# A change to a kernel

A Trainium2 kernel in raw Bass. Each change is traced through the code before it is run; then its result is given, and at the end why.

## The inputs

From the reference program:

~~~python
D_MODEL = 1024
BATCH = 1
SEQ = 1024
DEPTH = 1
DEC_BATCH = 1
DEC_SEQ = 64
PAST_LEN = 2048
CHUNK = 64
D_MIX = D_MODEL
POOL_WIDTH = D_MIX // 2
POOL_WINDOWS = (2, 4, 8, 16)
N_POOL_GROUPS = len(POOL_WINDOWS)
POOL_GROUP_W = POOL_WIDTH // N_POOL_GROUPS
POOL_HIST = max(POOL_WINDOWS) - 1
HEAD_DIM = 64
N_HEADS = (D_MIX - POOL_WIDTH) // HEAD_DIM
N_KV_HEADS = 2
GQ = N_HEADS // N_KV_HEADS
ATTN_WIDTH = N_HEADS * HEAD_DIM
KV_WIDTH = N_KV_HEADS * HEAD_DIM
IN_WIDTH = POOL_WIDTH + ATTN_WIDTH + 2 * KV_WIDTH
WINDOW = 128
PREV_CHUNKS = WINDOW // CHUNK
N_EXPERTS = 64
TOP_K = 6
N_EXPERT_GROUPS = 8
TOPK_GROUPS = 4
D_EXPERT = 256
D_SHARED = 256
ROUTED_SCALE = 2.5
EXPERT_BLOCK = 128
NORM_EPS = 1e-6
kernel_name = 'streaming_pool_swa_sink_moe'
_drawn_inputs = setup_inputs
def setup_inputs(seed: int = 0) -> dict:
    key = jax.random.key(seed)
    ks = jax.random.split(key, 24)
    def nrm(k, shape, scale):
        return jax.random.normal(k, shape, jnp.float32) * scale
    kv_rows = min(WINDOW, PAST_LEN)
    return {
        'x_prompt': nrm(ks[0], (BATCH, SEQ, D_MODEL), 1.0),
        'x_sample': nrm(ks[1], (DEC_BATCH, DEC_SEQ, D_MODEL), 1.0),
        'c_prompt': nrm(ks[2], (BATCH, D_MODEL), 1.0),
        'c_sample': nrm(ks[3], (DEC_BATCH, D_MODEL), 1.0),
        'state_pool': nrm(ks[4], (DEPTH, DEC_BATCH, POOL_HIST, POOL_WIDTH), 1.0),
        'cache_k': nrm(ks[5], (DEPTH, DEC_BATCH, kv_rows, N_KV_HEADS, HEAD_DIM), 1.0),
        'cache_v': nrm(ks[6], (DEPTH, DEC_BATCH, kv_rows, N_KV_HEADS, HEAD_DIM), 1.0),
        'w_ada': nrm(ks[7], (DEPTH, D_MODEL, 6 * D_MODEL), 0.5 * D_MODEL ** -0.5),
        'b_ada': nrm(ks[8], (DEPTH, 6 * D_MODEL), 0.02),
        'norm_gains': 1.0 + nrm(ks[9], (DEPTH, 4, D_MODEL), 0.05),
        'w_in': nrm(ks[10], (DEPTH, D_MODEL, IN_WIDTH), D_MODEL ** -0.5),
        'w_pool': nrm(ks[11], (DEPTH, N_POOL_GROUPS, POOL_GROUP_W, POOL_GROUP_W), POOL_GROUP_W ** -0.5),
        'pool_scale': 1.0 + nrm(ks[12], (DEPTH, POOL_WIDTH), 0.05),
        'attn_sinks': nrm(ks[13], (DEPTH, N_HEADS), 0.5),
        'w_out': nrm(ks[14], (DEPTH, D_MIX, D_MODEL), D_MIX ** -0.5),
        'w_router': nrm(ks[15], (DEPTH, D_MODEL, N_EXPERTS), D_MODEL ** -0.5),
        'router_bias': nrm(ks[16], (DEPTH, N_EXPERTS), 0.01),
        'w_gate': nrm(ks[17], (DEPTH, N_EXPERTS, D_MODEL, D_EXPERT), D_MODEL ** -0.5),
        'w_up': nrm(ks[18], (DEPTH, N_EXPERTS, D_MODEL, D_EXPERT), D_MODEL ** -0.5),
        'w_down': nrm(ks[19], (DEPTH, N_EXPERTS, D_EXPERT, D_MODEL), D_EXPERT ** -0.5),
        'ws_gate': nrm(ks[20], (DEPTH, D_MODEL, D_SHARED), D_MODEL ** -0.5),
        'ws_up': nrm(ks[21], (DEPTH, D_MODEL, D_SHARED), D_MODEL ** -0.5),
        'ws_down': nrm(ks[22], (DEPTH, D_SHARED, D_MODEL), D_SHARED ** -0.5),
    }
def setup_inputs(seed=0):
    import zlib
    import numpy as np
    out = dict(_drawn_inputs(seed))
    spreads = {}
    factors = {'attn_sinks': 8.0}
    for name, (base, spread) in spreads.items():
        noise = np.random.default_rng([zlib.crc32(name.encode()), seed]).standard_normal(out[name].shape)
        drawn = base * np.exp(spread * noise) if base else spread * noise
        out[name] = __import__('jax').numpy.asarray(drawn.astype(out[name].dtype))
    for name, factor in factors.items():
        out[name] = (out[name] * factor).astype(out[name].dtype)
    return out
~~~

## The kernel

This version passes the check below. Parts that the changes do not touch are left out, as marked.

~~~python
from contextlib import ExitStack
import concourse.bass as bass
from concourse import mybir
F32 = mybir.dt.float32
F32R = mybir.dt.float32r
BF16 = mybir.dt.bfloat16
I32 = mybir.dt.int32
U32 = mybir.dt.uint32
ALU = mybir.AluOpType
ACT = mybir.ActivationFunctionType
AX = mybir.AxisListType
P = 128
D = 1024
KD = D // P
SEQ, DEC = 1024, 64
N = SEQ + DEC
NT = -(-N // P)
ROWS = [min(P, N - P * t) for t in range(NT)]
CHUNK = 64
PW = 512
WINDOWS = (2, 4, 8, 16)
NG = len(WINDOWS)
HIST = max(WINDOWS) - 1
HD = 64
NJ = 4
KV = 128
WIN = 128
INW = PW + 512 + 2 * KV
NE, TOPK, EG, TOPG = 64, 6, 8, 4
DE = 256
KF = DE // P
SCALE_R = 2.5
EPS = 1e-6
MAX_TILES = -(-(N * TOPK + NE * P) // P)
GROUPS, GROUP = 7, 8
AHEAD = 3
assert NE - 1 + GROUPS * GROUP >= MAX_TILES and GROUP % 2 == 0 and NE % 2 == 0
TAB = NE + GROUPS * GROUP + AHEAD
RING = 4
HIS = 2
SBUF_AT = 16512
PIECES = 4
WSLOT = KD * 2 * DE + KF * D
UL = HIST + SEQ + HIST + DEC
US = HIST + SEQ
KL = SEQ + WIN + DEC
BLOCKS = [(0, 512), (512, 512), (1024, DEC)]
CHUNKS = [(0, 0, 64, "v", -1), (64, 0, 128, "v", 0)]
# ... lines 49 to 51 left out
def build(nc, x_prompt, x_sample, c_prompt, c_sample, state_pool, cache_k, cache_v, w_ada, b_ada,
# ... lines 53 to 55 left out
    with ExitStack() as ctx:
        def sb(name, shape, dt=F32):
            return ctx.enter_context(nc.sbuf_tensor(name, shape, dt))
        def sem(name):
            return ctx.enter_context(nc.semaphore(name))
        h2_rows = nc.dram_tensor("h2_rows", (N, D), F32, kind="Internal").ap()
        x1_rows = nc.dram_tensor("x1_rows", (N, D), F32, kind="Internal").ap()
        y_acc = nc.dram_tensor("y_acc", (N + P, D), F32, kind="Internal").ap()
        BIG, TR, XS, RW = RING * WSLOT, KD * N, NT * D, 4 * 2 * D
# ... lines 65 to 69 left out
        def f32r_at(name, where, n):
            return nc.alloc_sbuf_tensor_at(name, [P, n], F32R, offset=SBUF_AT + 4 * where)
# ... lines 72 to 74 left out
        MAT = KD * DE
# ... lines 76 to 80 left out
        mods = sb("mods", [P, 2 * KD, 2])
        a1 = sb("a1", [P, KD, 2])
# ... lines 83 to 113 left out
        hT = tr[:, :].rearrange("p (k n) -> p k n", k=KD)
        def tr_at(at, n):
            return tr[:, at:at + n]
# ... lines 117 to 121 left out
        def f32r_tiles(name, where, k):
            return f32r_at(name, where, k * P)[:, :].rearrange("p (k n) -> p k n", k=k)
        xTh, xTl = f32r_tiles("xTh", BIG + 6 * D, KD), f32r_tiles("xTl", BIG + 7 * D, KD)
        aTh, aTl = f32r_tiles("aTh", BIG + 8 * D, KF), f32r_tiles("aTl", BIG + 5 * D + 2 * DE, KF)
        def at(a, n):
            return big[:, a:a + n]
# ... lines 128 to 150 left out
        def g_buf(n):
            at_g[0] += n
            assert at_g[0] <= WSLOT - 2 * D
            return at(at_g[0] - n, n)
# ... lines 155 to 157 left out
        def x1_t(t):
            return at(WSLOT + D * t, D)
        def y_t(t):
            return at((3 * WSLOT + D * t) % BIG, D)
        def xf(t):
            return xs[:, WSLOT + D * (t % 3):WSLOT + D * (t % 3 + 1)]
# ... lines 164 to 168 left out
        def s_buf(n):
            at_s[0] += n
            assert at_s[0] <= NT * D
            return xs[:, at_s[0] - n:at_s[0]]
# ... lines 173 to 188 left out
        def h_buf(n):
            at_h[0] += n
            assert at_h[0] <= 3 * 2 * D
            return hb[:, at_h[0] - n:at_h[0]]
# ... lines 193 to 200 left out
        def small_g(n, k=NT):
            return g_buf(n * k).rearrange("p (t n) -> p t n", t=k)
# ... lines 203 to 208 left out
        ps = ctx.enter_context(nc.psum_tensor("ps", [P, 8, 512], F32))
        def bank(b):
            return ps[:, b, :]
        def pair(b):
            return ps[:, b:b + 2, :].rearrange("p b n -> p (b n)")
        const_pool = sem("const_pool")
# ... lines 215 to 228 left out
        ada_mm = sem("ada_mm")
        mods_s = sem("mods_s")
        row_mm = sem("row_mm")
        row_s = sem("row_s")
        dchain = sem("dchain")
        achain = sem("achain")
        pchain = sem("pchain")
        ss_s = sem("ss_s")
        ms_s = sem("ms_s")
        sq_s = sem("sq_s")
        rstd_s = sem("rstd_s")
        xn_s = sem("xn_s")
        ht_mm = sem("ht_mm")
        ht_s = sem("ht_s")
        misc_mm = sem("misc_mm")
        misc_ev = sem("misc_ev")
        uz_s = sem("uz_s")
        proj_mm = sem("proj_mm")
        ev_s = sem("ev_s")
        outs_mm = sem("outs_mm")
        outs_ev = sem("outs_ev")
        stored = sem("stored")
        outs_st = sem("outs_st")
        pool_st = sem("pool_st")
# ... lines 253 to 265 left out
        pv_mm = sem("pv_mm")
        o_s = sem("o_s")
# ... lines 268 to 297 left out
        shy_st = [sem(f"shy_st{b}") for b in range(2)]
# ... lines 299 to 325 left out
        added = sem("added")
# ... lines 327 to 332 left out
        def chained(eng, s):
            n = [0]
            def link(ins):
                n[0] += 1
                ins.then_inc(s, 1)
                eng.wait_ge(s, n[0])
            return link
        def rows_of(prompt, sample, t):
            return prompt[0, P * t:P * (t + 1), :] if t < SEQ // P else sample[0, :, :]
# ... lines 342 to 349 left out
        N_U = len(groups)
        for g in range(3):
            groups.append(("v", g, 0, 0))
        N_V = len(groups)
# ... lines 354 to 356 left out
        N_PROJ = len(groups)
# ... lines 358 to 360 left out
        VECS = [(2, 0, 1), (3, 2, None), (4, 1, 2), (5, 3, 3)]
        LAST_U = N_V + 10
        ROWS_AT = [6, N_U, N_V + 3, N_V + 9]
        def evac_group(eng, n, kind, c, a, n_):
            src = bank(n % 4)
            def copy(out, in_):
                return eng.activation(out, in_, ACT.Copy)
            if kind == "v":
                if c < 2:
                    return copy(vt[:, 4 * c:4 * c + 4, :], src.rearrange("p (t n) -> p t n", t=4))
                return copy(vt[0:DEC, 9, :], src[0:DEC, 0:KV])
            if kind == "pool":
                out, sc = hT[:, c, a:a + n_], colv[:, 96 + c:97 + c]
                return eng.activation(out, src[:, 0:n_], ACT.Copy, scale=sc)
            if c < NG:
                to = HIST + a if a < SEQ else US + HIST
                return copy(u[:, c, to:to + n_], src[:, 0:n_])
            if c < 8:
                return copy(q[:, c - 4, a:a + n_], src[:, 0:n_])
            to = a if a < SEQ else SEQ + WIN
            return copy(kT[:, to:to + n_], src[:, 0:n_])
        NCH = len(CHUNKS)
        def raw_of(e, m):
            return raw[m][:, bass.ds(((e + 1) & (RING - 1)) * WSLOT, MAT)]
        def lo_of(e, m, n=1):
            return lor[:, bass.ds(((e + 1) & (RING - 1)) * WSLOT + m * MAT, n * MAT)]
        def hi_of(e, m, n=1):
            if m == 2:
                return hi_dn[:, bass.ds((e & (HIS - 1)) * WSLOT, MAT)]
            return hi_gu[:, bass.ds((e & (HIS - 1)) * WSLOT + m * MAT, n * MAT)]
        def split_rest(eng, e, m):
            return eng.tensor_tensor(lo_of(e, m), raw_of(e, m), hi_of(e, m).bitcast(F32), ALU.subtract)
        def raw_at(m, s):
            return raw[m][:, s * WSLOT:s * WSLOT + MAT]
        def sh_raw(m):
            return raw_at(m, 3)
        def sh_lo(m):
            return lor[:, 3 * WSLOT + m * MAT:3 * WSLOT + (m + 1) * MAT]
        def sh_hi(m):
            return hi_dn[:, 0:MAT] if m == 2 else hi_gu[:, m * MAT:(m + 1) * MAT]
        def tiles(eng, tile, last):
            with eng.Fori(0, NE // 2 - 1) as p:
                tile(p * 2 + 1, 1)
                tile(p * 2 + 2, 0)
            with eng.Fori(0, GROUPS) as g:
                with eng.If(g * GROUP + (NE - 1) <= last):
                    with eng.Fori(0, GROUP // 2) as p:
                        for odd in (1, 0):
                            i = g * GROUP + p * 2 + (NE - odd)
                            with eng.If(i <= last):
                                tile(i, odd)
        def last_tile(eng, last, step):
            for odd in range(2):
                with eng.If((last & 1) == odd):
                    step(last, odd)
        block = ctx.enter_context(nc.Block())
        @block.sync
        def _(sp):
# ... lines 419 to 431 left out
            for t in range(6, NT):
                sp.wait_ge(ht_mm, t - 5)
                sp.dma_start(xb[t - 6][0:ROWS[t], :], rows_of(x_prompt, x_sample, t)).then_inc(x_in[t], 16)
            sp.dma_start(wpool, w_pool[0].rearrange("g c d -> c g d")).then_inc(wpool_s, 16)
# ... lines 436 to 452 left out
            sp.wait_ge(proj_mm, N_PROJ)
            sp.dma_start(wo[:, 0:NG, :], w_out[0, 0:PW].rearrange("(k p) n -> p k n", p=P)).then_inc(w_out_s, 16)
            for h in range(2):
                src = w_out[0, PW + 256 * h:PW + 256 * (h + 1)].rearrange("(j d) n -> d j n", d=HD)
                sp.dma_start(wo[64 * h:64 * h + 64, NG:NG + NJ, :], src).then_inc(w_out_s, 16)
            def load_gate_up(g, s):
                for m, v in enumerate((gate_v, up_v)):
                    src = v.rearrange("(g s) p n -> s g p n", s=RING)[s, bass.ds(g, 1)].rearrange("a p n -> (a p) n")
                    sp.dma_start(raw_at(m, (s + 1) % RING), src).then_inc(gu_slot[s], 16)
            def load_down(g, s):
                src = down_v.rearrange("(g s) p k n -> s g p k n", s=RING)[s, bass.ds(g, 1)].rearrange("a p k n -> (a p) k n")
                sp.dma_start(raw_at(2, (s + 1) % RING).rearrange("p (k n) -> p k n", k=KF), src).then_inc(dn_slot[s], 16)
            def load_expert(g, s):
                load_gate_up(g, s)
                load_down(g, s)
            sp.wait_ge(pv_mm, NCH)
            sp.wait_ge(outs_st, 64)
            for t in range(3):
# ... lines 471 to 491 left out
            for t in range(NT):
                sp.wait_ge(shy_s, t + 1)
                sp.dma_start(y_acc[P * t:P * t + ROWS[t], :], shy[t % 2][0:ROWS[t], :]).then_inc(shy_st[t % 2], 16)
                if t in (4, 5):
                    sp.wait_ge(gu_slot[t - 4], 32)
# ... lines 497 to 499 left out
            for b in range(2):
                sp.wait_ge(shy_st[b], 16 * ((NT + 1 - b) // 2))
            sp.wait_ge(shd_mm, NT)
            sp.wait_ge(tables, 1)
# ... lines 504 to 536 left out
            last = sp.value_load(lasti[0:1, NE - 1:NE], min_val=NE - 1, max_val=MAX_TILES - 1)
            sp.wait_ge(added, 16 * (last + 3))
            for t in range(NT):
                sp.dma_start(y_t(t)[0:ROWS[t], :], y_acc[P * t:P * t + ROWS[t], :]).then_inc(y_in[t], 16)
# ... lines 541 to 546 left out
        def _(pool):
            link = chained(pool, pchain)
            pool.dma_start(sink[0:64, :], attn_sinks[0:1, 0:NJ].to_broadcast([64, NJ])).then_inc(misc_in, 16)
            pool.dma_start(sink[64:128, :], attn_sinks[0:1, NJ:2 * NJ].to_broadcast([64, NJ])).then_inc(misc_in, 16)
            pool.dma_start(rbias[:, :], router_bias[0:1, :].to_broadcast([P, NE])).then_inc(misc_in, 16)
            pool.dma_start(wrt[:, :, :].rearrange("p k n -> p (k n)"), w_router[0].rearrange("(p k) n -> p (k n)", k=KD)).then_inc(misc_in, 16)
# ... lines 553 to 556 left out
            for r in (0, P // 2):
                pool.dma_start(y_acc[N + r:N + r + P // 2, :], x_prompt[0, r:r + P // 2, :]).then_inc(added, 16)
            link(pool.memset(ident[:, :], 0.0))
            pool.affine_select(out=ident[:, :], in_=ident[:, :], compare_op=ALU.not_equal, fill=1.0, base=0,
# ... lines 561 to 586 left out
            for n, (qc, _, _, _, _) in enumerate(CHUNKS):
                if n >= 2:
                    pool.wait_ge(sc_mm, n - 1)
                for h in range(2):
                    r = slice(64 * h, 64 * h + 64)
                    pool.tensor_copy(qbd[n % 2][r, :, r], q[r, :, qc:qc + CHUNK]).then_inc(qbd_s, 1)
                    pool.wait_ge(qbd_s, 2 * n + h + 1)
            def rest(out, of, hi):
                return pool.tensor_tensor(out, of, hi.bitcast(F32), ALU.subtract)
            def sh_x(t):
                r = slice(0, ROWS[t])
                pool.wait_ge(xh_s, t + 1)
                rest(Xl[t % 2][:, :, r], hT[:, :, P * t:P * t + ROWS[t]], Xh[t % 2][:, :, r]).then_inc(xl_s, 1)
            for t in range(NT):
                r, c = slice(0, ROWS[t]), t // (SEQ // P)
# ... lines 602 to 616 left out
            def sh_act(t):
                r = slice(0, ROWS[t])
                pool.wait_ge(ath_s, t + 1)
                rest(aTsl[:, :, r], actTs[:, :, r], aTsh[:, :, r]).then_inc(sht_s, 1)
# ... lines 621 to 627 left out
                    pool.wait_ge(sht_mm, t)
                pool.tensor_tensor(acts[r, :], sgs[r, :], ups[r, :], ALU.mult).then_inc(sha_s, 1)
                if t + 2 < NT:
                    sh_x(t + 2)
            pool.wait_ge(xl_s, NT)
            for b in range(2):
                ins = pool.memset(xg[b], 0.0)
            ins.then_inc(uz_s, 1)
            sh_act(NT - 1)
            for b in range(2):
                pool.wait_ge(shy_st[b], 16 * ((NT + 1 - b) // 2))
            pool.wait_ge(added, 32)
            gather_bound, add_bound = pool.to_reg(N - 1), pool.to_reg(N + P - 1)
            def gather(i, b):
                pool.wait_ge(idx_s, i + 1)
                pool.sem_inc(pool_turn, 1)
                pool.indirect_dma_start(out=xg[b], out_offset=None, in_=h2_rows,
                                        in_offset=bass.IndirectOffsetOnAxis(ap=idxg[b][:, 0:1], axis=0),
                                        bounds_check=gather_bound, oob_is_err=False).then_inc(gathered[b], 16)
            def scatter_add(i, b):
                pool.wait_ge(added, 16 * (i + 2))
                pool.wait_ge(yw_s, i + 2)
                pool.sem_inc(pool_turn, 1)
                pool.indirect_dma_start(out=y_acc, out_offset=bass.IndirectOffsetOnAxis(ap=idxs[b][:, 0:1], axis=0),
                                        in_=yw[b], in_offset=None, bounds_check=add_bound,
                                        compute_op=ALU.add).then_inc(added, 16)
            def down_rest(e):
                pool.wait_ge(round_d, e + 1)
                split_rest(pool, e, 2).then_inc(lo_d, 1)
            pool.wait_ge(uz_s, 3)
            gather(0, 0)
            gather(1, 1)
            pool.wait_ge(xt_mm, 1)
            gather(2, 0)
            down_rest(0)
            pool.wait_ge(xt_mm, 2)
            gather(3, 1)
            pool.wait_ge(tables, 1)
            last = pool.value_load(lasti[0:1, NE - 1:NE], min_val=NE - 1, max_val=MAX_TILES - 1)
            def tile(i, odd):
                f = pool.value_load(ftab[0:1, bass.ds(i, 1)], min_val=0, max_val=2)
                e = pool.value_load(etab[0:1, bass.ds(i, 1)], min_val=0, max_val=NE - 1)
                with pool.If(f > 0):
                    down_rest(e)
                pool.wait_ge(xt_mm, i + 2)
                gather(i + AHEAD, 1 - odd)
                scatter_add(i - 1, 1 - odd)
# ... lines 675 to 677 left out
                r = slice(0, ROWS[t])
                pool.wait_ge(fin_g, t + 1)
                pool.tensor_tensor(x1_t(t)[r, :], x1_t(t)[r, :], y_t(t)[r, :], ALU.add).then_inc(fin_s[0], 1)
        @block.scalar
        def _(act):
            link = chained(act, achain)
            act.wait_ge(colv_s, 1)
            act.activation(sil[:, :, :].rearrange("p k c -> p c k"), colv[:, 80:96].rearrange("p (c k) -> p c k", c=2),
                           ACT.Silu).then_inc(sil_s, 1)
            act.wait_ge(ms_s, 1)
            for g in range(3):
                three = range(3 * g, 3 * g + 3)
                for t in three:
                    r = slice(0, ROWS[t])
                    act.wait_ge(x_in[t], 16)
                    ins = act.activation(pair(4)[r, :], xb[t % 6][r, :], ACT.Square, accum_out=ss[r, t:t + 1])
                    if t < 3 * g + 2:
                        link(ins)
                    else:
                        ins.then_inc(ss_s, 1)
                act.wait_ge(ms_s, g + 2)
                act.activation(rstd[:, 3 * g:3 * g + 3], ss[:, 3 * g:3 * g + 3], ACT.Sqrt).then_inc(sq_s, 1)
                act.wait_ge(rstd_s, g + 1)
                for t in three:
                    r = slice(0, ROWS[t])
                    act.activation(xb[t % 6][r, :], xb[t % 6][r, :], ACT.Copy, scale=rstd[r, t:t + 1]).then_inc(xn_s, 1)
                if g == 0:
                    for b in range(4):
                        act.wait_ge(ada_mm, b + 1)
                        act.activation(mrow[:, 512 * b:512 * (b + 1)], bank(b)[0:2, :], ACT.Copy).then_inc(mrow_s, 1)
            for n, (kind, c, a, n_) in enumerate(groups):
                act.wait_ge(proj_mm, n + 1)
                evac_group(act, n, kind, c, a, n_).then_inc(ev_s, 1)
                if n == N_PROJ - 1:
                    act.wait_ge(outs_mm, 2)
                    act.wait_ge(row_s, 8)
                    act.activation(outst_p[:, 0, :], bank(4)[0:HIST, :], ACT.Copy)
                    act.activation(outst_p[:, 1, :], bank(5)[0:HIST, :], ACT.Copy)
                    act.activation(outst_k[:, 0, :], bank(6)[:, 0:KV], ACT.Copy)
                    act.activation(outst_k[0:DEC, 1, :], bank(6)[0:DEC, KV:2 * KV], ACT.Copy).then_inc(outs_ev, 1)
                    act.wait_ge(outs_ev, 1)
                    act.dma_start(pool_p[0, 0], outst_p[:, 0, :]).then_inc(outs_st, 16)
# ... lines 720 to 722 left out
            def exps(n):
                b, nk = n % 3, CHUNKS[n][2]
                act.wait_ge(mx_s, n + 1)
                if n >= 3:
                    act.wait_ge(pt_mm, n - 2)
                act.activation(small[:, b, 3, :], small[:, b, 2, :], ACT.Exp)
                for j in range(NJ):
                    src = ps[:, 2 * (n % 2) + j // 2, 192 * (j % 2):192 * (j % 2) + nk]
                    ins = act.activation(probs[b][:, j, 0:nk], src, ACT.Exp, bias=small[:, b, 1, j:j + 1],
                                         scale=HD ** -0.5, accum_out=small[:, b, 4, j:j + 1])
                ins.then_inc(ex_s, 1)
            def copy_pta(n):
                act.wait_ge(pt_mm, n + 1)
                if n >= 2:
                    act.wait_ge(pv_mm, n - 1)
                nk = CHUNKS[n][2]
                if nk >= 128:
                    act.activation(pta[n % 2], bank(4).rearrange("p (j n) -> p j n", j=NJ), ACT.Copy).then_inc(pta_s, 1)
                else:
                    act.sem_inc(pta_s, 1)
            for m in range(NCH + 2):
                if m < NCH:
                    exps(m)
                if m >= 2:
                    copy_pta(m - 2)
            def h2t_copy(t):
                act.wait_ge(h2t_mm, t + 1)
                act.activation(hT[:, :, P * t:P * t + ROWS[t]],
                               pair(4).rearrange("p (k n) -> p k n", k=KD)[:, :, 0:ROWS[t]], ACT.Copy).then_inc(h2t_s, 1)
            def round_x(t):
                r = slice(0, ROWS[t])
                act.wait_ge(h2t_s, t + 1)
                if t >= 2:
                    act.wait_ge(shg_mm, t - 1)
                act.activation(Xh[t % 2][:, :, r], hT[:, :, P * t:P * t + ROWS[t]], ACT.Copy).then_inc(xh_s, 1)
            for t in range(NT):
                r = slice(0, ROWS[t])
# ... lines 760 to 762 left out
                if t >= 1:
                    act.wait_ge(h2_s, t)
                act.activation(junkf[r, :], pair(2 * (t % 2))[r, :], ACT.Square, accum_out=ss1[r, t:t + 1]).then_inc(ssm_s, 1)
                if t >= 1:
                    h2t_copy(t - 1)
                if 3 <= t < 6:
                    act.wait_ge(wsh_s, 48)
                    act.activation(sh_hi(t - 3), sh_raw(t - 3), ACT.Copy).then_inc(wsh_hi, 1)
                act.wait_ge(msm_s, t + 1)
                act.activation(r1[r, t:t + 1], ss1[r, t:t + 1], ACT.Sqrt).then_inc(sqm_s, 1)
# ... lines 773 to 777 left out
            def round_gate_up(e):
                act.wait_ge(gu_ready, e + 1)
                for m in range(2):
                    act.activation(hi_of(e, m), raw_of(e, m), ACT.Copy).then_inc(round_gu, 1)
            def round_down(e):
                act.wait_ge(dn_ready, e + 1)
                act.activation(hi_of(e, 2), raw_of(e, 2), ACT.Copy).then_inc(round_d, 1)
            def sh_silu(t):
                r = slice(0, ROWS[t])
                act.wait_ge(shg_mm, t + 1)
                if t >= 1:
                    act.wait_ge(sha_s, t)
                act.activation(sgs[r, :], bank(2)[r, 0:DE], ACT.Silu).then_inc(shs_s, 1)
                act.activation(ups[r, :], bank(2)[r, DE:2 * DE], ACT.Copy).then_inc(shs_s, 1)
            def sh_tail(t):
                r = slice(0, ROWS[t])
                act.wait_ge(shd_mm, t + 1)
                if t >= 2:
                    act.wait_ge(shy_st[t % 2], 16 * (t // 2))
                act.activation(shy[t % 2][r, :], pair(0)[r, :], ACT.Copy).then_inc(shy_s, 1)
            def at_copy(t):
                r = slice(0, ROWS[t])
                act.wait_ge(sht_mm, t + 1)
                src = bank(3)[:, 0:DE].rearrange("p (k n) -> p k n", k=KF)[:, :, r]
                act.activation(actTs[:, :, r], src, ACT.Copy)
                act.activation(aTsh[:, :, r], src, ACT.Copy).then_inc(ath_s, 1)
            sh_silu(0)
            for b in range(3):
# ... lines 806 to 824 left out
            def round_next(i):
                f = act.value_load(ftab[0:1, bass.ds(i + 1, 1)], min_val=0, max_val=2)
                e = act.value_load(etab[0:1, bass.ds(i + 1, 1)], min_val=0, max_val=NE - 1)
                with act.If(f > 1):
                    round_gate_up(e + 1)
            def xt_copy(i):
                act.wait_ge(xt_mm, i + 1)
                act.activation(xTh, pair(0).rearrange("p (k n) -> p k n", k=KD), ACT.Copy).then_inc(xt_s, 1)
            def silu_of(i):
                act.wait_ge(gu_mm, i + 1)
                act.activation(sg, bank(4)[:, 0:DE], ACT.Silu).then_inc(silu_s, 1)
            def at_copy(i):
                act.wait_ge(at_mm, i + 1)
                act.activation(aTh, bank(5)[:, 0:DE].rearrange("p (k n) -> p k n", k=KF), ACT.Copy).then_inc(at_s, 1)
            def y_of(i, b):
                act.wait_ge(slot_col, i + 1)
                act.wait_ge(dn_mm, i + 1)
                act.activation(yw[b], pair(2), ACT.Copy, scale=wcol[b][:, 0:1]).then_inc(yw_s, 1)
            act.wait_ge(tables, 1)
            act.wait_ge(shd_mm, NT)
# ... lines 845 to 851 left out
            def tile(i, odd):
                f = act.value_load(ftab[0:1, bass.ds(i, 1)], min_val=0, max_val=2)
                e = act.value_load(etab[0:1, bass.ds(i, 1)], min_val=0, max_val=NE - 1)
                at_copy(i - 1)
                with act.If(f > 0):
                    round_down(e)
                act.wait_ge(gu_mm, i + 1)
                act.wait_ge(act_s, i)
                act.activation(sg, bank(4)[:, 0:DE], ACT.Silu).then_inc(silu_s, 1)
                xt_copy(i + 1)
                round_next(i)
                y_of(i - 1, 1 - odd)
# ... lines 864 to 878 left out
        def _(dve):
# ... lines 880 to 888 left out
            def mean_eps(s):
                return dve.tensor_scalar(s, s, 1.0 / D, EPS, ALU.mult, ALU.add)
            def rms_of_three(g):
                dve.wait_ge(ss_s, g + 1)
                mean_eps(ss[:, 3 * g:3 * g + 3]).then_inc(ms_s, 1)
                dve.wait_ge(sq_s, g + 1)
                dve.reciprocal(rstd[:, 3 * g:3 * g + 3], rstd[:, 3 * g:3 * g + 3]).then_inc(rstd_s, 1)
            rms_of_three(0)
            dve.wait_ge(mcol_mm, 1)
            dve.wait_ge(colv_s, 1)
            link(dve.tensor_tensor(mods[:, :, :], bank(6)[:, 0:4 * KD].rearrange("p (r c) -> p r c", c=2),
                                   colv[:, 0:2 * KD].unsqueeze(2).to_broadcast([P, 2 * KD, 2]), ALU.add))
            dve.scalar_tensor_tensor(a1[:, :, :], mods[:, KD:2 * KD, :], 1.0,
                                     colv[:, 48:48 + KD].unsqueeze(2).to_broadcast([P, KD, 2]), ALU.add, ALU.mult)\
                .then_inc(mods_s, 1)
            dve.wait_ge(mods_s, 1)
            rms_of_three(1)
            for t in range(NT):
                c = t // (SEQ // P)
                if t == 3:
                    rms_of_three(2)
                dve.wait_ge(ht_mm, t + 1)
                src = pair(2 * (t % 2))
                for k in range(KD):
                    ins = dve.tensor_scalar(hT[:, k, P * t:P * t + ROWS[t]], src[:, P * k:P * k + ROWS[t]],
                                            a1[:, k, c:c + 1], mods[:, k, c:c + 1], ALU.mult, ALU.add)
                ins.then_inc(ht_s, 1)
            dve.wait_ge(misc_mm, 1)
            dve.tensor_copy(u[:, :, US:US + HIST], bank(4)[:, 0:NG * HIST].rearrange("p (g n) -> p g n", g=NG))
            dve.tensor_copy(kT[:, SEQ:SEQ + WIN], bank(5)[:, 0:WIN]).then_inc(misc_ev, 1)
            def pooling():
                dve.wait_ge(ev_s, N_U)
                dve.wait_ge(outs_mm, 1)
# ... lines 922 to 958 left out
            def maxima(n):
                b, nk = n % 3, CHUNKS[n][2]
                dve.wait_ge(sc_mm, n + 1)
                if n >= 3:
                    dve.wait_ge(pr_s, n - 2)
                s = ps[:, 2 * (n % 2):2 * (n % 2) + 2, 0:384].rearrange("p a (c n) -> p a c n", c=2)[:, :, :, 0:nk]
                v = small[:, b, :, :]
                link(dve.tensor_reduce(v[:, 0, :], s, AX.X, ALU.max))
                link(dve.scalar_tensor_tensor(v[:, 0, :], v[:, 0, :], HD ** -0.5, sink[:, :], ALU.mult, ALU.max))
                link(dve.tensor_scalar(v[:, 1, :], v[:, 0, :], -1.0, None, ALU.mult))
                dve.tensor_tensor(v[:, 2, :], sink[:, :], v[:, 1, :], ALU.add).then_inc(mx_s, 1)
            def normalise(n):
                b, nk = n % 3, CHUNKS[n][2]
                v = small[:, b, :, :]
                dve.wait_ge(ex_s, n + 1)
                link(dve.tensor_tensor(v[:, 5, :], v[:, 3, :], v[:, 4, :], ALU.add))
                link(dve.reciprocal(v[:, 6, :], v[:, 5, :]))
                dve.tensor_tensor(probs[b][:, :, 0:nk], probs[b][:, :, 0:nk],
                                  v[:, 6, :].unsqueeze(2).to_broadcast([P, NJ, nk]), ALU.mult).then_inc(pr_s, 1)
            def copy_ptb(n):
                dve.wait_ge(pt_mm, n + 1)
                if n >= 2:
                    dve.wait_ge(pv_mm, n - 1)
                if CHUNKS[n][2] % 128:
                    dve.tensor_copy(ptb[n % 2], bank(5)[0:64, :].rearrange("p (j n) -> p j n", j=NJ)).then_inc(ptb_s, 1)
                else:
                    dve.sem_inc(ptb_s, 1)
            def copy_o(n):
                dve.wait_ge(pv_mm, n + 1)
                qc = CHUNKS[n][0]
                dve.tensor_copy(hT[:, NG:NG + NJ, qc:qc + CHUNK],
                                bank(6 + n % 2)[:, 0:NJ * CHUNK].rearrange("p (j n) -> p j n", j=NJ)).then_inc(o_s, 1)
            dve.wait_ge(misc_in, 16 * 6)
            for m in range(NCH + 3):
                if m < NCH:
                    maxima(m)
                if 1 <= m <= NCH:
                    normalise(m - 1)
                if 2 <= m <= NCH + 1:
                    copy_ptb(m - 2)
                if m >= 3:
                    copy_o(m - 3)
            dve.wait_ge(row_s, 8)
            for t in range(NT):
                r, c = slice(0, ROWS[t]), t // (SEQ // P)
                dve.wait_ge(ssm_s, t + 1)
                mean_eps(ss1[r, t:t + 1]).then_inc(msm_s, 1)
                dve.wait_ge(sqm_s, t + 1)
                link(dve.reciprocal(r1[r, t:t + 1], r1[r, t:t + 1]))
                dve.scalar_tensor_tensor(tmpf[r, :], pair(2 * (t % 2))[r, :], r1[r, t:t + 1], rowsb[r, 0, c, :],
                                         ALU.mult, ALU.mult).then_inc(res_s, 1)
                dve.wait_ge(ssx_s, t + 1)
# ... lines 1011 to 1101 left out
            def one_hot(i, e=None):
                if e is None:
                    e = dve.value_load(etab[0:1, bass.ds(i, 1)], min_val=0, max_val=NE - 1)
                dve.scalar_tensor_tensor(oh, pos[:, bass.ds(e, 1), :].rearrange("p a t -> p t a").to_broadcast([P, NT, P]),
                                         base[:, bass.ds(i, 1)], iota1[:, :].unsqueeze(1).to_broadcast([P, NT, P]),
                                         ALU.subtract, ALU.is_equal).then_inc(oh_s, 1)
            def slots(i, b, first=False):
                s = bank(6)
                if not first:
                    dve.wait_ge(gathered[b], 8 * (i - b))
                dve.wait_ge(slot_mm, i + 1)
                dve.tensor_reduce(sl[:, 0:1], s[:, 0:2], AX.X, ALU.add)
                dve.tensor_reduce(wtab[:, bass.ds(i, 1)], s[:, 2:5], AX.X, ALU.add).then_inc(dstep, 1)
                dve.wait_ge(dstep, 2 * i + 1)
                dve.tensor_scalar(sl[:, 1:2], sl[:, 0:1], 0.0, padcol[:, 0:1], ALU.is_equal, ALU.mult).then_inc(dstep, 1)
                dve.wait_ge(dstep, 2 * i + 2)
                dve.scalar_tensor_tensor(itab[:, bass.ds(i, 1)], sl[:, 0:1], -1.0, sl[:, 1:2], ALU.add, ALU.add)
                dve.scalar_tensor_tensor(idxg[b][:, 0:1], sl[:, 0:1], -1.0, sl[:, 1:2], ALU.add, ALU.add).then_inc(idx_s, 1)
            def act_of(i):
                dve.wait_ge(silu_s, i + 1)
                dve.tensor_tensor(act_m, sg, bank(4)[:, DE:2 * DE], ALU.mult).then_inc(act_s, 1)
            def mat_rest(e, m):
                dve.wait_ge(round_gu, 2 * e + m + 1)
                split_rest(dve, e, m).then_inc(lo_gu, 1)
            def gate_up_rest(e):
                for m in range(2):
                    mat_rest(e, m)
            def xt_rest(i):
                dve.wait_ge(xt_s, i + 1)
                dve.tensor_tensor(xTl, pair(0).rearrange("p (k n) -> p k n", k=KD), xTh.bitcast(F32), ALU.subtract)\
                    .then_inc(xtl_s, 1)
            def at_rest(i):
                dve.wait_ge(at_s, i + 1)
                dve.tensor_tensor(aTl, bank(5)[:, 0:DE].rearrange("p (k n) -> p k n", k=KF), aTh.bitcast(F32), ALU.subtract)\
                    .then_inc(atl_s, 1)
            def slot_columns(i, b):
                dve.tensor_copy(wcol[b][:, 0:1], wtab[:, bass.ds(i, 1)])
                dve.tensor_copy(idxs[b][:, 0:1], itab[:, bass.ds(i, 1)]).then_inc(slot_col, 1)
# ... lines 1140 to 1155 left out
            def rests(i):
                f = dve.value_load(ftab[0:1, bass.ds(i + 1, 1)], min_val=0, max_val=2)
                e = dve.value_load(etab[0:1, bass.ds(i + 1, 1)], min_val=0, max_val=NE - 1)
                with dve.If(f > 1):
                    mat_rest(e + 1, 0)
                at_rest(i)
                with dve.If(f > 1):
                    mat_rest(e + 1, 1)
            rests(0)
            def tile(i, odd):
                act_of(i)
                xt_rest(i + 1)
                e = dve.value_load(etab[0:1, bass.ds(i + AHEAD + 1, 1)], min_val=0, max_val=NE - 1)
                slots(i + AHEAD, 1 - odd)
                dve.wait_ge(added, 16 * i)
                slot_columns(i - 1, 1 - odd)
                one_hot(i + AHEAD + 1, e)
                rests(i)
            tiles(dve, tile, last)
            dve.wait_ge(added, 16 * (last + 1))
            last_tile(dve, last, slot_columns)
            for g in range(3):
                three = slice(3 * g, 3 * g + 3)
                dve.wait_ge(fin_ss, g + 1)
                mean_eps(ss3[:, three]).then_inc(fin_ms, 1)
                dve.wait_ge(fin_sq, g + 1)
                link(dve.reciprocal(r3[:, three], r3[:, three]))
# ... lines 1183 to 1190 left out
        def _(pe):
            pe.wait_ge(const_pool, 1)
            pe.wait_ge(small_in, 16 * 5)
            pe.transpose(bank(7)[:, 0:100], stg[:, :], ident[0:100, 0:100]).then_inc(stg_t, 1)
            def transposes(t):
                r = slice(0, ROWS[t])
                pe.wait_ge(xn_s, t + 1)
                if t >= 2:
                    pe.wait_ge(ht_s, t - 1)
                for k in range(KD):
                    ins = pe.transpose(pair(2 * (t % 2))[:, P * k:P * k + ROWS[t]], xb[t % 6][r, P * k:P * (k + 1)],
                                       ident[r, r])
                ins.then_inc(ht_mm, 1)
            pe.wait_ge(sil_s, 1)
            for b in range(4):
                pe.wait_ge(ada_in[b], 16)
                for k in range(KD):
                    ins = pe.matmul(bank(b)[0:2, :], sil[:, k, :], ada[b][:, k, :], start=(k == 0), stop=(k == KD - 1))
                ins.then_inc(ada_mm, 1)
# ... lines 1210 to 1220 left out
            def ada_rows(i):
                pe.wait_ge(acc_s, 2 * KD * (i + 1))
                if i >= 1:
                    pe.wait_ge(row_s, 2 * i)
                for c in range(2):
                    for half in range(2):
                        ins = pe.matmul(bank((6 if c == 0 else 4) + half), ones[:, :], acc[c][:, 512 * half:512 * (half + 1)],
                                        start=True, stop=True)
                ins.then_inc(row_mm, 1)
            pe.wait_ge(w_in_s[0], 16)
            pe.wait_ge(misc_ev, 1)
            for n, (kind, c, a, n_) in enumerate(groups):
                if n == 0:
                    pe.wait_ge(ht_s, NT)
                if n == N_U:
                    pe.wait_ge(w_in_s[1], 16)
                if n == N_V:
                    pe.wait_ge(w_in_s[2], 16)
                if n in ROWS_AT:
                    ada_rows(ROWS_AT.index(n))
                if n >= 4:
                    pe.wait_ge(ev_s, n - 3)
                out = bank(n % 4)
                if kind == "ct":
                    for k in range(KD):
                        ins = pe.matmul(out[:, 0:n_], w1[:, k, P * c:P * (c + 1)], hT[:, k, a:a + n_], start=(k == 0), stop=(k == KD - 1))
                elif kind == "v":
                    for t in range(4 * c, min(4 * c + 4, NT)):
# ... lines 1249 to 1265 left out
                if n == N_PROJ - 1:
                    pe.wait_ge(ev_s, N_PROJ)
                    pe.transpose(bank(6)[:, 0:KV], kT[:, SEQ - WIN:SEQ], ident[:, :])
                    pe.transpose(bank(6)[0:DEC, KV:2 * KV], kT[:, SEQ + WIN:KL], ident[:, :]).then_inc(outs_mm, 1)
            def scores(n):
                b, (qc, kc, nk, _, _) = n % 2, CHUNKS[n]
                pe.wait_ge(qbd_s, 2 * (n + 1))
                if n >= 2:
                    pe.wait_ge(ex_s, n - 1)
                for j in range(NJ):
                    ins = pe.matmul(ps[:, 2 * b + j // 2, 192 * (j % 2):192 * (j % 2) + nk], qbd[b][:, j, :],
                                    kT[:, kc:kc + nk], start=True, stop=True)
                ins.then_inc(sc_mm, 1)
            def prob_t(n):
                b, nk = n % 3, CHUNKS[n][2]
                pe.wait_ge(pr_s, n + 1)
                if n >= 1:
                    pe.wait_ge(pta_s, n)
                    pe.wait_ge(ptb_s, n)
                for j in range(NJ):
                    if nk >= 128:
                        ins = pe.transpose(bank(4)[:, P * j:P * (j + 1)], probs[b][:, j, 0:128], ident[:, :])
                    if nk % 128:
                        ins = pe.transpose(bank(5)[0:64, P * j:P * (j + 1)], probs[b][:, j, nk - 64:nk], ident[:, :])
                ins.then_inc(pt_mm, 1)
            def pv(n):
# ... lines 1292 to 1295 left out
                if n >= 2:
                    pe.wait_ge(o_s, n - 1)
                for h in range(2):
                    r = slice(64 * h, 64 * h + 64)
# ... lines 1300 to 1302 left out
                    if nk % 128:
                        ins = pe.matmul(out, v[0:64, tile + 1, r], ptb[b][:, :, r], start=(nk == 64), stop=True)
                ins.then_inc(pv_mm, 1)
            pe.wait_ge(ev_s, len(groups))
            pe.wait_ge(outs_ev, 1)
            pe.wait_ge(vodd_s, 48)
            for m in range(NCH + 3):
# ... lines 1310 to 1313 left out
                if m >= 3:
                    pv(m - 3)
            pe.wait_ge(o_s, NCH)
            pe.wait_ge(w_out_s, 48)
            def mix(t):
                if t >= 2:
                    pe.wait_ge(res_s, t - 1)
                for half in range(2):
                    for k in range(KD):
                        ins = pe.matmul(bank(2 * (t % 2) + half)[0:ROWS[t], :], hT[:, k, P * t:P * t + ROWS[t]],
                                        wo[:, k, 512 * half:512 * half + 512], start=(k == 0), stop=(k == KD - 1))
                ins.then_inc(mix_mm, 1)
            def h2_t(t):
                r = slice(0, ROWS[t])
                pe.wait_ge(h2_s, t + 1)
                if t >= 1:
                    pe.wait_ge(h2t_s, t)
                for k in range(KD):
                    ins = pe.transpose(pair(4)[:, P * k:P * k + ROWS[t]], h2p[t % 2][r, P * k:P * (k + 1)], ident[r, r])
                ins.then_inc(h2t_mm, 1)
            def logits(t):
                pe.wait_ge(h2t_s, t + 1)
                out = bank(6 + t // 8)[0:ROWS[t], NE * (t % 8):NE * (t % 8 + 1)]
                for k in range(KD):
                    ins = pe.matmul(out, hT[:, k, P * t:P * t + ROWS[t]], wrt[:, k, :], start=(k == 0), stop=(k == KD - 1))
                ins.then_inc(log_mm, 1)
# ... lines 1340 to 1346 left out
            def passes(out, at_h, at_l, w_h, w_l, k, first, last):
                pe.matmul(out, at_h[:, k, :], w_h, start=first, stop=False)
                pe.matmul(out, at_h[:, k, :], w_l, start=False, stop=False)
                return pe.matmul(out, at_l[:, k, :], w_h, start=False, stop=last)
            def swiglu_in(b, xh, xl, wh, wl):
                gh, gl = [w.rearrange("p (m k n) -> p m k n", m=2, k=KD) for w in (wh, wl)]
                for k in range(KD):
                    ins = passes(bank(b), xh, xl, gh[:, :, k, :], gl[:, :, k, :], k, k == 0, k == KD - 1)
                return ins
            def swiglu_out(b, ah, al, wh, wl):
                for half in range(2):
                    c = slice(512 * half, 512 * half + 512)
                    dh, dl = [w.rearrange("p (k n) -> p k n", k=KF) for w in (wh, wl)]
                    for k in range(KF):
                        ins = passes(bank(b + half), ah, al, dh[:, k, c], dl[:, k, c], k, k == 0, k == KF - 1)
                return ins
            at_lo = 3 * WSLOT
            def sh_in(t):
                pe.wait_ge(xl_s, t + 1)
                if t >= 1:
                    pe.wait_ge(shs_s, 2 * t)
                swiglu_in(2, Xh[t % 2], Xl[t % 2], hi_gu[:, 0:2 * MAT], lor[:, at_lo:at_lo + 2 * MAT]).then_inc(shg_mm, 1)
            def sh_out(t):
                pe.wait_ge(sht_s, t + 1)
                if t >= 1:
                    pe.wait_ge(shy_s, t)
                swiglu_out(0, aTsh, aTsl, hi_dn[:, 0:MAT], lor[:, at_lo + 2 * MAT:at_lo + 3 * MAT]).then_inc(shd_mm, 1)
            def sh_t(t):
                r = slice(0, ROWS[t])
                pe.wait_ge(sha_s, t + 1)
                if t >= 1:
                    pe.wait_ge(shd_mm, t)
                for k in range(KF):
                    ins = pe.transpose(bank(3)[:, P * k:P * k + ROWS[t]], acts[r, P * k:P * (k + 1)], ident[r, r])
                ins.then_inc(sht_mm, 1)
# ... lines 1382 to 1401 left out
            def expert(i):
                return pe.value_load(etab[0:1, bass.ds(i, 1)], min_val=0, max_val=NE - 1)
            def slots(i, e=None, first=False):
                e = expert(i) if e is None else e
                if not first:
                    pe.wait_ge(idx_s, i)
                pe.wait_ge(oh_s, i + 1)
                for t in range(NT):
                    ins = pe.matmul(bank(6)[:, 0:5], oh[:, t, :], wp[:, t, bass.ds(e, 1), :].rearrange("p a c -> p (a c)"),
                                    start=(t == 0), stop=(t == NT - 1))
                ins.then_inc(slot_mm, 1)
            def x_t(i, b):
                pe.wait_ge(gathered[b], 8 * (i - b) + 16)
                for k in range(KD):
                    ins = pe.transpose(pair(0)[:, P * k:P * (k + 1)], xg[b][:, P * k:P * (k + 1)], ident[:, :])
                ins.then_inc(xt_mm, 1)
            def expert_in(i, e):
                pe.wait_ge(lo_gu, 2 * e + 2)
                pe.wait_ge(xtl_s, i + 1)
                swiglu_in(4, xTh, xTl, hi_of(e, 0, 2), lo_of(e, 0, 2)).then_inc(gu_mm, 1)
            def act_t(i):
                pe.wait_ge(act_s, i + 1)
                for k in range(KF):
                    ins = pe.transpose(bank(5)[:, P * k:P * (k + 1)], act_m[:, P * k:P * (k + 1)], ident[:, :])
                ins.then_inc(at_mm, 1)
            def expert_out(i, e):
                pe.wait_ge(yw_s, i + 1)
                pe.wait_ge(lo_d, e + 1)
                pe.wait_ge(atl_s, i + 1)
                swiglu_out(2, aTh, aTl, hi_of(e, 2), lo_of(e, 2)).then_inc(dn_mm, 1)
            sh_t(NT - 1)
            pe.wait_ge(tables, 1)
            slots(0, first=True)
            slots(1)
            sh_out(NT - 1)
            pe.wait_ge(shy_s, NT)
            x_t(0, 0)
            slots(2)
            expert_in(0, expert(0))
            x_t(1, 1)
            slots(3)
            last = pe.value_load(lasti[0:1, NE - 1:NE], min_val=NE - 1, max_val=MAX_TILES - 1)
            def tile(i, odd):
                e_out, e_in, e_next = expert(i - 1), expert(i), expert(i + AHEAD)
                act_t(i - 1)
                expert_in(i, e_in)
                x_t(i + 1, 1 - odd)
                slots(i + AHEAD, e_next)
                expert_out(i - 1, e_out)
# ... lines 1451 to 1453 left out
_INS = ["x_prompt", "x_sample", "c_prompt", "c_sample", "state_pool", "cache_k", "cache_v", "w_ada", "b_ada",
        "norm_gains", "w_in", "w_pool", "pool_scale", "attn_sinks", "w_out", "w_router", "router_bias",
        "w_gate", "w_up", "w_down", "ws_gate", "ws_up", "ws_down"]
_OUTS = [(1, SEQ, D), (1, DEC, D), (1, 1, HIST, PW), (1, 1, WIN, 2, HD), (1, 1, WIN, 2, HD),
         (1, 1, HIST, PW), (1, 1, WIN, 2, HD), (1, 1, WIN, 2, HD)]
def kernel(**inputs):
# ... lines 1460 to 1465 left out
    for name in _INS:
# ... lines 1467 to 1472 left out
        args.append(nc.dram_tensor(f"in_{name}_dram", a.shape, _mybir.dt.from_np(a.dtype), kind="ExternalInput").ap())
    for i, shape in enumerate(_OUTS):
        args.append(nc.dram_tensor(f"out_{i}_dram", shape, F32, kind="ExternalOutput").ap())
# ... lines 1476 to 1479 left out
~~~

## The check

Each version is built for the chip and then run in the instruction-level simulator with its race detector on. The run must end, and the outputs must be finite and agree with the reference within bounds. A version can fail by a data race, a semaphore race, a deadlock, NaN or inf, wrong values, a read of memory that it has not written, or a refusal by the build. The simulator fills memory that was never written with NaN and refuses most reads of bytes that still belong to an earlier tile. The race detector takes semaphore waits and drains, with what follows from them, as order. Queue order serves between TensorE's matmuls and transposes, except in the row-tile case below; on another engine it does not order a compute instruction's write after an earlier compute instruction's read, whatever the distance. It also counts as data races, when nothing orders them, two engines on one PSUM bank and 32-partition quadrant, reads included; two matmuls from different row tiles of one tiling mode into one bank and quadrant; and two Pool instructions in which different Q7 cores both read or both write the same 16 partitions, the cores being counted from each operand's start partition. A wait on an engine's compute instruction covers its earlier compute instructions. Most reads of SBUF or PSUM bytes last written under another tensor's name are refused, padding included.

## Change 1, to the kernel above

~~~diff
--- before.py
+++ after.py
@@ -240,6 +240,7 @@
         xn_s = sem("xn_s")
         ht_mm = sem("ht_mm")
         ht_s = sem("ht_s")
+        hta_s = sem("hta_s")
         misc_mm = sem("misc_mm")
         misc_ev = sem("misc_ev")
         uz_s = sem("uz_s")
@@ -634,9 +635,6 @@
                 ins = pool.memset(xg[b], 0.0)
             ins.then_inc(uz_s, 1)
             sh_act(NT - 1)
-            for b in range(2):
-                pool.wait_ge(shy_st[b], 16 * ((NT + 1 - b) // 2))
-            pool.wait_ge(added, 32)
             gather_bound, add_bound = pool.to_reg(N - 1), pool.to_reg(N + P - 1)
             def gather(i, b):
                 pool.wait_ge(idx_s, i + 1)
@@ -662,6 +660,9 @@
             down_rest(0)
             pool.wait_ge(xt_mm, 2)
             gather(3, 1)
+            for b in range(2):
+                pool.wait_ge(shy_st[b], 16 * ((NT + 1 - b) // 2))
+            pool.wait_ge(added, 32)
             pool.wait_ge(tables, 1)
             last = pool.value_load(lasti[0:1, NE - 1:NE], min_val=NE - 1, max_val=MAX_TILES - 1)
             def tile(i, odd):
@@ -684,6 +685,13 @@
             act.wait_ge(colv_s, 1)
             act.activation(sil[:, :, :].rearrange("p k c -> p c k"), colv[:, 80:96].rearrange("p (c k) -> p c k", c=2),
                            ACT.Silu).then_inc(sil_s, 1)
+            def modulate(t):
+                c = t // (SEQ // P)
+                act.wait_ge(ht_mm, t + 1)
+                for k in range(KD // 2, KD):
+                    ins = act.activation(hT[:, k, P * t:P * t + ROWS[t]], pair(2 * (t % 2))[:, P * k:P * k + ROWS[t]],
+                                         ACT.Identity, scale=a1[:, k, c:c + 1], bias=mods[:, k, c:c + 1])
+                ins.then_inc(hta_s, 1)
             act.wait_ge(ms_s, 1)
             for g in range(3):
                 three = range(3 * g, 3 * g + 3)
@@ -705,6 +713,9 @@
                     for b in range(4):
                         act.wait_ge(ada_mm, b + 1)
                         act.activation(mrow[:, 512 * b:512 * (b + 1)], bank(b)[0:2, :], ACT.Copy).then_inc(mrow_s, 1)
+                    act.wait_ge(mods_s, 1)
+                for t in three:
+                    modulate(t)
             for n, (kind, c, a, n_) in enumerate(groups):
                 act.wait_ge(proj_mm, n + 1)
                 evac_group(act, n, kind, c, a, n_).then_inc(ev_s, 1)
@@ -740,11 +751,18 @@
                     act.activation(pta[n % 2], bank(4).rearrange("p (j n) -> p j n", j=NJ), ACT.Copy).then_inc(pta_s, 1)
                 else:
                     act.sem_inc(pta_s, 1)
-            for m in range(NCH + 2):
+            def copy_o(n):
+                act.wait_ge(pv_mm, n + 1)
+                qc = CHUNKS[n][0]
+                act.activation(hT[:, NG:NG + NJ, qc:qc + CHUNK],
+                               bank(6 + n % 2)[:, 0:NJ * CHUNK].rearrange("p (j n) -> p j n", j=NJ), ACT.Copy).then_inc(o_s, 1)
+            for m in range(NCH + 3):
                 if m < NCH:
                     exps(m)
-                if m >= 2:
+                if 2 <= m <= NCH + 1:
                     copy_pta(m - 2)
+                if m >= 3:
+                    copy_o(m - 3)
             def h2t_copy(t):
                 act.wait_ge(h2t_mm, t + 1)
                 act.activation(hT[:, :, P * t:P * t + ROWS[t]],
@@ -909,7 +927,7 @@
                     rms_of_three(2)
                 dve.wait_ge(ht_mm, t + 1)
                 src = pair(2 * (t % 2))
-                for k in range(KD):
+                for k in range(KD // 2):
                     ins = dve.tensor_scalar(hT[:, k, P * t:P * t + ROWS[t]], src[:, P * k:P * k + ROWS[t]],
                                             a1[:, k, c:c + 1], mods[:, k, c:c + 1], ALU.mult, ALU.add)
                 ins.then_inc(ht_s, 1)
@@ -983,21 +1001,14 @@
                     dve.tensor_copy(ptb[n % 2], bank(5)[0:64, :].rearrange("p (j n) -> p j n", j=NJ)).then_inc(ptb_s, 1)
                 else:
                     dve.sem_inc(ptb_s, 1)
-            def copy_o(n):
-                dve.wait_ge(pv_mm, n + 1)
-                qc = CHUNKS[n][0]
-                dve.tensor_copy(hT[:, NG:NG + NJ, qc:qc + CHUNK],
-                                bank(6 + n % 2)[:, 0:NJ * CHUNK].rearrange("p (j n) -> p j n", j=NJ)).then_inc(o_s, 1)
             dve.wait_ge(misc_in, 16 * 6)
-            for m in range(NCH + 3):
+            for m in range(NCH + 2):
                 if m < NCH:
                     maxima(m)
                 if 1 <= m <= NCH:
                     normalise(m - 1)
                 if 2 <= m <= NCH + 1:
                     copy_ptb(m - 2)
-                if m >= 3:
-                    copy_o(m - 3)
             dve.wait_ge(row_s, 8)
             for t in range(NT):
                 r, c = slice(0, ROWS[t]), t // (SEQ // P)
@@ -1197,6 +1208,7 @@
                 pe.wait_ge(xn_s, t + 1)
                 if t >= 2:
                     pe.wait_ge(ht_s, t - 1)
+                    pe.wait_ge(hta_s, t - 1)
                 for k in range(KD):
                     ins = pe.transpose(pair(2 * (t % 2))[:, P * k:P * k + ROWS[t]], xb[t % 6][r, P * k:P * (k + 1)],
                                        ident[r, r])
@@ -1232,6 +1244,7 @@
             for n, (kind, c, a, n_) in enumerate(groups):
                 if n == 0:
                     pe.wait_ge(ht_s, NT)
+                    pe.wait_ge(hta_s, NT)
                 if n == N_U:
                     pe.wait_ge(w_in_s[1], 16)
                 if n == N_V:
@@ -1432,8 +1445,8 @@
             sh_t(NT - 1)
             pe.wait_ge(tables, 1)
             slots(0, first=True)
+            sh_out(NT - 1)
             slots(1)
-            sh_out(NT - 1)
             pe.wait_ge(shy_s, NT)
             x_t(0, 0)
             slots(2)
~~~

### Trace

1. The diff, hunk by hunk:
 - A new semaphore, `hta_s`.
 - Pool: the `shy_st` and `added, 32` waits move from before `gather(0, 0)` to after `gather(3, 1)`.
 - ACT: a new `modulate(t)` writes `hT[:, 4:8, ...]` from the upper half of `pair(2 * (t % 2))`, using `a1` and `mods`, and increments `hta_s`.
 - ACT's `for g` loop: `mods_s` is awaited when g = 0, and `modulate(t)` runs for three t at the end of every g.
 - ACT's attention loop takes over `copy_o` (banks 6 and 7 to `hT`, `o_s`), with NCH + 3 trips.
 - DVE: modulation is cut to k = 0..3, and `copy_o` goes, leaving NCH + 2 trips.
 - PE: `transposes` and projection group 0 also wait on `hta_s`.
 - PE: `sh_out(NT - 1)` goes before `slots(1)`.

2. Do DVE and ACT now meet in one PSUM bank while modulating tile t? DVE reads `src[:, P * k:...]` for k = 0..3, columns 0..511, which is bank 0 for even t and bank 2 for odd t. ACT reads k = 4..7, columns 512..1023, bank 1 or 3. The banks differ, and the Trainium skill's PSUM page (PSUM — Partial Sum Buffer) places the collision on one bank and quadrant. The `hT` planes written are disjoint too (k 0..3 against 4..7).

3. Are ACT's operands ready and legal? `mods` is written under `link`, and `a1` then increments `mods_s`. ACT waits `act.wait_ge(mods_s, 1)` once, before its first `modulate`. Both are `[P, 1]` slices used as scale and bias, fp32 in SBUF, which the ScalarE page allows as per-partition pointers. The function `Identity` is a shipped one. `ACT.Identity` with scale and bias computes the same affine as DVE's mult and add.

4. Is reuse of the banks guarded? `transposes(t)` for t >= 2 waits `ht_s, t - 1` and `hta_s, t - 1`. For t = 2 that is 1 each: both engines have finished tile 0 in banks 0 and 1. For t = 8 it is 7 each, tile 6. Group 0 waits for 9 of each. Reuse is ordered, provided the counts can be reached.

5. Can the counts be reached? ACT's program with g = 0: three Squares on tiles 0..2, the last incrementing `ss_s` to 1; `act.wait_ge(ms_s, 2)`; Sqrt; `rstd_s, 1`; three scalings raising `xn_s` to 3; four `mrow` copies; `mods_s, 1`; then `modulate(0)`, `modulate(1)`, `modulate(2)`. Only after these does g = 1 start, whose Square of tile 5 raises `ss_s` to 2.

6. DVE's program over the same stretch: `rms_of_three(0)` needs `ss_s` 1, which arrives, and gives `ms_s` and `rstd_s`. Then `mcol_mm`, `mods`, `a1`, `mods_s` 1. Then `dve.wait_ge(mods_s, 1)` and `rms_of_three(1)`, before `for t in range(NT)`. `rms_of_three(1)` begins with `dve.wait_ge(ss_s, g + 1)`, that is `ss_s` >= 2. DVE has not yet modulated tile 0, so `ht_s` is 0.

7. PE over the same stretch: `transposes(0)` needs `xn_s` 1, and `transposes(1)` needs `xn_s` 2; neither waits for `ht_s`. `ht_mm` reaches 2, so ACT passes `modulate(0)` and `modulate(1)`, and `hta_s` reaches 2. `transposes(2)` then has `pe.wait_ge(ht_s, t - 1)` with t = 2: `ht_s` >= 1. `ht_mm` 3 depends on it.

8. Does the ring close? ACT in `modulate(2)` waits `ht_mm` >= 3, which `transposes(2)` gives. PE in `transposes(2)` waits `ht_s` >= 1, which DVE's t = 0 trip gives. DVE in `rms_of_three(1)` waits `ss_s` >= 2, which ACT's g = 1 Squares give, and these stand behind `modulate(2)` on ACT's in-order queue. The three waits hold each other. Before the change ACT ran straight on to g = 1 after the `mrow` copies, so `ss_s` reached 2 without any `ht_mm`.

9. Could another increment break the ring? In the printed lines `ht_mm` is raised only by `transposes`, `ht_s` only by DVE's modulation loop, and `ss_s` only by ACT's group Squares, once per group since the other two go through `link`. Lines 1210 to 1220, where PE calls `transposes`, are left out, but any call for t = 2 carries the printed `ht_s` wait. Input loads do not matter: tiles 0..5 use `xb[0..5]`, and only tiles 6 and up wait on `ht_mm`.

10. The attention move, briefly. ACT's `copy_o(n)` waits `pv_mm, n + 1` and reads bank 6 or 7; PE's `pv` waits `o_s, n - 1` before reusing a bank, and `mix` waits `o_s, NCH`. For trip m ACT does `exps(m)`, `copy_pta(m - 2)`, `copy_o(m - 3)`. `pv(m - 3)` needs the transposed probabilities of chunk m - 3, whose ACT copy came at trip m - 1, so no new ring appears from the printed lines; part of `pv` and of PE's loop is left out.

11. The moved Pool waits, briefly. Gathers read `h2_rows` and write `xg`; `shy_st` and `added` concern `y_acc`, which only `scatter_add` touches, and every scatter lies in `tile`, after the new place of the waits. Whether stores of `h2_rows` are covered by `uz_s, 3` rests on left-out lines. `scatter_add` itself also waits `added, 16 * (i + 2)`.

12. PE's swap, briefly. `sh_out(8)` waits `sht_s` 9 and `shy_s` 8, from Pool's `sh_act(8)` and ACT's tails. Pool now does `sh_act(8)` before any gather, as earlier, and neither value depends on `slots(1)` in the printed lines. It uses banks 0 and 1; `slots(1)` uses bank 6. `x_t(0, 0)` still follows `pe.wait_ge(shy_s, NT)`.

13. Weighing: steps 2 to 4 find the split itself sound in banks, operands and reuse. Step 8's ring depends on program order and semaphore counts alone, so it is met on every schedule, early, before any attention or expert code runs. The uncertain points in steps 10 and 11 come later. The forecast is a deadlock of ACT, PE and DVE at tile 2, with ACT at `ht_mm` 3, PE at `ht_s` 1 and DVE at `ss_s` 2.

Verdict before the run: it deadlocks (chance of passing: 3 in 100).

### Result

The version deadlocked.

~~~text
DeadlockException: Deadlock detected!
simulate(): machine quiescent with 25 timeline(s) still parked — deadlock:
  core 0 I-1190: parked on SemWait { wait: SyncWait { sync_type: semaphore, id: 143, ant_name: Some("ht_mm"), wait_mode: sem_ge_imm, wait_value: Some(3), wait_reg: None }, receive_overhead_ns: 8 }
  core 0 I-2446: parked on SemWait { wait: SyncWait { sync_type: semaphore, id: 138, ant_name: Some("ss_s"), wait_mode: sem_ge_imm, wait_value: Some(2), wait_reg: None }, receive_overhead_ns: 7 }
[cut]
~~~

## Trying a fix

Step 8's ring: `ht_mm` 3 is ACT's wait in `modulate(2)`, `ss_s` 2 is DVE's in `rms_of_three(1)`; the message is cut before PE. `modulate(5)` before group 2's Squares repeats it. ACT must finish each next group before modulating the previous one.

~~~diff
--- before.py
+++ after.py
@@ -715,6 +715,9 @@
                         act.activation(mrow[:, 512 * b:512 * (b + 1)], bank(b)[0:2, :], ACT.Copy).then_inc(mrow_s, 1)
                     act.wait_ge(mods_s, 1)
-                for t in three:
-                    modulate(t)
+                if g == 1:
+                    for t in range(3):
+                        modulate(t)
+            for t in range(3, NT):
+                modulate(t)
             for n, (kind, c, a, n_) in enumerate(groups):
                 act.wait_ge(proj_mm, n + 1)
~~~

Group 1's Squares now precede every `modulate`, so `ss_s` reaches 2. `modulate(0)` to `modulate(2)` supply `hta_s` for `transposes(2)`, whose `ht_mm` 3 releases the load of tile 8; group 2 then raises `ss_s` to 3 before `modulate(3)`. Bank counts are unchanged. The main risk is a second fault hidden behind this one: Pool's moved waits may have ordered the stores of `h2_rows`, which are left out. Chance of passing: 77 in 100.

The patched version passed the check.

The pass confirms that the reordering cures the ring in the simulator, though the patched version was not run on a chip. ACT's tiles 0 to 2 now wait behind group 1, tiles 3 to 5 behind group 2. "ACT must" is too strong, since DVE's `rms_of_three` calls could move instead. Of `modulate(0)` to `modulate(2)`, only the first supplies `transposes(2)`. The `h2_rows` risk was a guess at left-out lines.

## Why change 1 failed

The rule comes from the code: an engine's queue runs in order, so a wait placed ahead of one of the same engine's increments never ends when what it waits for depends, directly or through other engines, on that increment.

Before the change, in the printed lines, ACT's group loop was tied to `ht_mm` only in group 2, through the loads of tiles 6 to 8 and through `rms_of_three(2)`, which follows DVE's first three trips; DVE's first trip lets PE reach the `ht_mm` 3 that both need.

A chip would be expected to hang too, though this is not run: the Trainium skill's page on debugging hangs lists unsatisfiable semaphore waits as a hang's cause.

The trace in hindsight. The forecast was right. Step 8 decided it, on steps 5 to 7.

Step 11 is false in "`y_acc`, which only `scatter_add` touches": `sp.dma_start(y_acc[P * t:...` and `pool.dma_start(y_acc[N + r:...` write it too, and the final `y_t(t)` loads read it. The conclusion about the gathers does not depend on those words. "Every scatter lies in `tile`" is false as well: `tile(i)` runs for i from 1 to `last` and scatters tiles 0 to `last - 1`, while `sp.wait_ge(added, 16 * (last + 3))` needs one more, which likely stands in left-out lines. That one also comes after the moved waits, since `scatter_add(last)` needs the earlier scatters and `last` itself, so the order holds.

Steps 9, 10 and 11 lean partly on left-out lines, and say so. The patched version keeps the split, ACT's `copy_o`, the moved Pool waits and the PE swap, so their doubts are settled for the simulator. The trace named no second fault; the same ring one group later, at `rms_of_three(2)`, went unseen there.

To carry over. When an engine is given a new wait, walk each engine's queue in program order and check that what it waits for does not depend, directly or through other engines, on an increment that stands later in the waiting engine's own queue; in a loop, repeat this for every trip, not just the first.
